# Retuned interleaving rates for the background adaLN modulation work across the attention output, w_out and FFN up-projection phases

A Trainium2 kernel in Tile, reviewed for correctness before it was run.

## The reference

~~~python
import math
import jax, jax.numpy as jnp
from jax import lax
import numpy as np
D_MODEL = 2048
BATCH = 1
SEQ = 256
DEPTH = 1
CONV_CH = 1024
CONV_KERNEL = 31
N_HEADS = 8
HEAD_DIM = 128
ATTN_WIDTH = N_HEADS * HEAD_DIM
ROT_DIM = HEAD_DIM // 4
ROPE_THETA = 500000.0
MOBA_BLOCK = 256
MOBA_TOPK = 3
Q_CHUNK = 64
N_BRANCH = 2
D_FF = 5632
FFN_CONV = 3
LN_EPS = 1e-5
DEEPNORM_ALPHA = (2.0 * DEPTH) ** 0.25
DEEPNORM_BETA = (8.0 * DEPTH) ** -0.25
IN_SPLITS = [2 * CONV_CH,
             2 * CONV_CH + ATTN_WIDTH,
             2 * CONV_CH + 2 * ATTN_WIDTH,
             2 * CONV_CH + 3 * ATTN_WIDTH]
IN_COLS = 2 * CONV_CH + 3 * ATTN_WIDTH + N_BRANCH * D_MODEL
kernel_name = "hybrid_conformer_moba_convffn_deepnorm_adaln"
def layer_norm(x, g, b):
    xf = x.astype(jnp.float32)
    mu = xf.mean(-1, keepdims=True)
    var = jnp.square(xf - mu).mean(-1, keepdims=True)
    return ((xf - mu) * lax.rsqrt(var + LN_EPS)).astype(x.dtype) * g + b
def causal_depthwise_conv(x, w, b):
    k = w.shape[0]
    xp = jnp.pad(x, ((0, 0), (k - 1, 0), (0, 0)))
    y = lax.conv_general_dilated(xp, w[:, None, :].astype(x.dtype), window_strides=(1,), padding="VALID",
                                 dimension_numbers=("NWC", "WIO", "NWC"),
                                 feature_group_count=x.shape[-1])
    return y + b
def rope_tables(seq_len, dtype):
    pos = jnp.arange(seq_len, dtype=jnp.float32)
    inv_freq = ROPE_THETA ** (-jnp.arange(0, ROT_DIM, 2, dtype=jnp.float32) / ROT_DIM)
    ang = pos[:, None] * inv_freq[None, :]
    return jnp.cos(ang).astype(dtype), jnp.sin(ang).astype(dtype)
def apply_partial_rope(x, cos, sin):
    half = ROT_DIM // 2
    x1, x2, rest = x[..., :half], x[..., half:ROT_DIM], x[..., ROT_DIM:]
    c = cos[None, :, None, :]
    s = sin[None, :, None, :]
    return jnp.concatenate([x1 * c - x2 * s, x1 * s + x2 * c, rest], axis=-1)
def moba_attention(q, k, v):
    b, h, s, dh = q.shape
    sp = -(-s // MOBA_BLOCK) * MOBA_BLOCK
    pad = ((0, 0), (0, 0), (0, sp - s), (0, 0))
    q, k, v = jnp.pad(q, pad), jnp.pad(k, pad), jnp.pad(v, pad)
    nb = sp // MOBA_BLOCK
    ks = min(MOBA_TOPK, nb)
    kb = k.reshape(b, h, nb, MOBA_BLOCK, dh)
    vb = v.reshape(b, h, nb, MOBA_BLOCK, dh)
    k_mean = kb.astype(jnp.float32).mean(axis=3)
    gate = jnp.einsum("bhsd,bhnd->bhsn", q.astype(jnp.float32), k_mean)
    q_block = jnp.arange(sp) // MOBA_BLOCK
    fully_past = jnp.arange(nb)[None, :] < q_block[:, None]
    gate = jnp.where(fully_past, gate, -jnp.inf)
    _, sel = lax.top_k(gate, ks)
    n_chunks = sp // Q_CHUNK
    q_c = q.reshape(b, h, n_chunks, Q_CHUNK, dh).transpose(2, 0, 1, 3, 4)
    sel_c = sel.reshape(b, h, n_chunks, Q_CHUNK, ks).transpose(2, 0, 1, 3, 4)
    gather_blocks = jax.vmap(jax.vmap(lambda blocks, idx: blocks[idx]))
    scale = HEAD_DIM ** -0.5
    def chunk_attend(args):
        ci, qc, selc = args
        q_start = ci * Q_CHUNK
        blk = q_start // MOBA_BLOCK
        q_pos = q_start + jnp.arange(Q_CHUNK)
        k_sel = gather_blocks(kb, selc)
        v_sel = gather_blocks(vb, selc)
        k_own = lax.dynamic_index_in_dim(kb, blk, axis=2, keepdims=False)
        v_own = lax.dynamic_index_in_dim(vb, blk, axis=2, keepdims=False)
        s_sel = jnp.einsum("bhqd,bhqntd->bhqnt", qc, k_sel,
                           preferred_element_type=jnp.float32).reshape(b, h, Q_CHUNK, ks * MOBA_BLOCK) * scale
        s_own = jnp.einsum("bhqd,bhtd->bhqt", qc, k_own, preferred_element_type=jnp.float32) * scale
        sel_ok = jnp.repeat(jnp.arange(ks) < blk, MOBA_BLOCK)
        own_ok = (blk * MOBA_BLOCK + jnp.arange(MOBA_BLOCK))[None, :] <= q_pos[:, None]
        logits = jnp.concatenate([jnp.where(sel_ok, s_sel, -jnp.inf),
                                  jnp.where(own_ok, s_own, -jnp.inf)], axis=-1)
        p = jax.nn.softmax(logits, axis=-1).astype(v.dtype)
        p_sel = p[..., :ks * MOBA_BLOCK].reshape(b, h, Q_CHUNK, ks, MOBA_BLOCK)
        p_own = p[..., ks * MOBA_BLOCK:]
        return (jnp.einsum("bhqnt,bhqntd->bhqd", p_sel, v_sel)
                + jnp.einsum("bhqt,bhtd->bhqd", p_own, v_own))
    out = lax.map(chunk_attend, (jnp.arange(n_chunks), q_c, sel_c))
    out = out.transpose(1, 2, 0, 3, 4).reshape(b, h, sp, dh)
    return out[:, :, :s]
def token_mixer(u, cos, sin, w_in, conv_dw_w, conv_dw_b, conv_ln_g, conv_ln_b,
                w_conv_out, b_conv_out, w_attn_out, w_out):
    b, s, _ = u.shape
    proj = u @ w_in
    glu_in, q, k, v, gate_logits = jnp.split(proj, IN_SPLITS, axis=-1)
    a_lin, a_gate = jnp.split(glu_in, 2, axis=-1)
    hc = a_lin * jax.nn.sigmoid(a_gate)
    hc = causal_depthwise_conv(hc, conv_dw_w, conv_dw_b)
    hc = jax.nn.silu(layer_norm(hc, conv_ln_g, conv_ln_b))
    y_conv = hc @ w_conv_out + b_conv_out
    q = apply_partial_rope(q.reshape(b, s, N_HEADS, HEAD_DIM), cos, sin).transpose(0, 2, 1, 3)
    k = apply_partial_rope(k.reshape(b, s, N_HEADS, HEAD_DIM), cos, sin).transpose(0, 2, 1, 3)
    v = v.reshape(b, s, N_HEADS, HEAD_DIM).transpose(0, 2, 1, 3)
    o = moba_attention(q, k, v).transpose(0, 2, 1, 3).reshape(b, s, ATTN_WIDTH)
    y_attn = o @ w_attn_out
    g_conv, g_attn = jnp.split(jax.nn.sigmoid(gate_logits), N_BRANCH, axis=-1)
    return (g_conv * y_conv + g_attn * y_attn) @ w_out
def conv_ffn(u, w_up, ffn_dw_w, ffn_dw_b, w_down):
    hid = u @ w_up
    a, val = jnp.split(hid, 2, axis=-1)
    a = causal_depthwise_conv(a, ffn_dw_w, ffn_dw_b)
    return (jax.nn.silu(a) * val) @ w_down
def setup_inputs(seed: int = 0) -> dict:
    key = jax.random.key(seed)
    ks = jax.random.split(key, 24)
    f32 = jnp.float32
    L = DEPTH
    def nrm(k, shape, scale):
        return jax.random.normal(k, shape, f32) * scale
    return {
        "x": nrm(ks[0], (BATCH, SEQ, D_MODEL), 1.0),
        "c": nrm(ks[1], (BATCH, D_MODEL), 1.0),
        "w_ada": nrm(ks[2], (L, D_MODEL, 6 * D_MODEL), 0.1 * D_MODEL ** -0.5),
        "b_ada": nrm(ks[3], (L, 6 * D_MODEL), 0.02),
        "w_in": nrm(ks[4], (L, D_MODEL, IN_COLS), D_MODEL ** -0.5),
        "conv_dw_w": nrm(ks[5], (L, CONV_KERNEL, CONV_CH), CONV_KERNEL ** -0.5),
        "conv_dw_b": nrm(ks[6], (L, CONV_CH), 0.02),
        "conv_ln_g": 1.0 + nrm(ks[7], (L, CONV_CH), 0.02),
        "conv_ln_b": nrm(ks[8], (L, CONV_CH), 0.02),
        "w_conv_out": nrm(ks[9], (L, CONV_CH, D_MODEL), CONV_CH ** -0.5),
        "b_conv_out": nrm(ks[10], (L, D_MODEL), 0.02),
        "w_attn_out": nrm(ks[11], (L, ATTN_WIDTH, D_MODEL), ATTN_WIDTH ** -0.5),
        "w_out": nrm(ks[12], (L, D_MODEL, D_MODEL), D_MODEL ** -0.5 * DEEPNORM_BETA),
        "ln1_g": 1.0 + nrm(ks[13], (L, D_MODEL), 0.02),
        "ln1_b": nrm(ks[14], (L, D_MODEL), 0.02),
        "w_up": nrm(ks[15], (L, D_MODEL, 2 * D_FF), D_MODEL ** -0.5),
        "ffn_dw_w": nrm(ks[16], (L, FFN_CONV, D_FF), FFN_CONV ** -0.5),
        "ffn_dw_b": nrm(ks[17], (L, D_FF), 0.02),
        "w_down": nrm(ks[18], (L, D_FF, D_MODEL), D_FF ** -0.5 * DEEPNORM_BETA),
        "ln2_g": 1.0 + nrm(ks[19], (L, D_MODEL), 0.02),
        "ln2_b": nrm(ks[20], (L, D_MODEL), 0.02),
    }
def reference(x, c, w_ada, b_ada, w_in, conv_dw_w, conv_dw_b, conv_ln_g, conv_ln_b,
              w_conv_out, b_conv_out, w_attn_out, w_out, ln1_g, ln1_b,
              w_up, ffn_dw_w, ffn_dw_b, w_down, ln2_g, ln2_b):
    cos, sin = rope_tables(x.shape[1], x.dtype)
    c_act = jax.nn.silu(c)
    for l in range(DEPTH):
        mod = c_act @ w_ada[l] + b_ada[l]
        shift1, scale1, gate1, shift2, scale2, gate2 = jnp.split(mod[:, None, :], 6, axis=-1)
        u = x * (1 + scale1) + shift1
        y = token_mixer(u, cos, sin, w_in[l], conv_dw_w[l], conv_dw_b[l], conv_ln_g[l], conv_ln_b[l],
                        w_conv_out[l], b_conv_out[l], w_attn_out[l], w_out[l])
        x = layer_norm(DEEPNORM_ALPHA * x + (1 + gate1) * y, ln1_g[l], ln1_b[l])
        u = x * (1 + scale2) + shift2
        y = conv_ffn(u, w_up[l], ffn_dw_w[l], ffn_dw_b[l], w_down[l])
        x = layer_norm(DEEPNORM_ALPHA * x + (1 + gate2) * y, ln2_g[l], ln2_b[l])
    return x
_first_inputs = setup_inputs
def setup_inputs(seed=0):
    import zlib
    import numpy as np
    out = dict(_first_inputs(seed))
    spreads = {}
    factors = {'b_ada': 3.487,
     'conv_dw_b': 7.624,
     'conv_ln_g': 8.0,
     'conv_ln_b': 8.0,
     'b_conv_out': 8.0,
     'ffn_dw_b': 8.0,
     'ln2_g': 2.915,
     'ln2_b': 2.87}
    for name, (base, spread) in spreads.items():
        noise = np.random.default_rng([zlib.crc32(name.encode()), seed]).standard_normal(out[name].shape)
        drawn = base * np.exp(spread * noise) if base else spread * noise
        out[name] = __import__('jax').numpy.asarray(drawn.astype(out[name].dtype))
    for name, factor in factors.items():
        out[name] = (out[name] * factor).astype(out[name].dtype)
    return out
_narrow_inputs = setup_inputs
def setup_inputs(seed=0):
    out = dict(_narrow_inputs(seed))
    wider = {'conv_ln_g': 3.68, 'conv_ln_b': 3.77, 'ln2_g': 3.27, 'ln2_b': 3.28}
    for name, times in wider.items():
        mean = out[name].mean()
        out[name] = (mean + times * (out[name] - mean)).astype(out[name].dtype)
    return out
_drawn_inputs = setup_inputs
def setup_inputs(seed=0):
    import zlib
    import numpy as np
    out = dict(_drawn_inputs(seed))
    spreads = {}
    factors = {}
    for name, (base, spread) in spreads.items():
        noise = np.random.default_rng([zlib.crc32(name.encode()), seed]).standard_normal(out[name].shape)
        drawn = base * np.exp(spread * noise) if base else spread * noise
        out[name] = __import__('jax').numpy.asarray(drawn.astype(out[name].dtype))
    for name, factor in factors.items():
        out[name] = (out[name] * factor).astype(out[name].dtype)
    return out
~~~

## The kernel before

This version passed the check below.

~~~python
from collections import deque
from contextlib import ExitStack
import concourse.bass as bass
import concourse.tile as tile
from concourse import mybir
from concourse._compat import with_exitstack
F32 = mybir.dt.float32
F32R = mybir.dt.float32r
AF = mybir.ActivationFunctionType
OP = mybir.AluOpType
AX = mybir.AxisListType
PSUM = bass.MemoryType.PSUM
D = 2048
S = 256
KT = D // 128
CC = 1024
CT = CC // 128
CK = 31
H = 8
HD = 128
ROT = 32
FF = 5632
FT = FF // 128
EPS = 1e-5
ALPHA = 2.0 ** 0.25
QSCALE = HD ** -0.5
NEG = -1e30
@with_exitstack
def layer_kernel(ctx: ExitStack, tc: tile.TileContext, x, c, w_ada, b_ada, w_in, conv_dw_w, conv_dw_b,
                 conv_ln_g, conv_ln_b, w_conv_out, b_conv_out, w_attn_out, w_out, ln1_g, ln1_b,
                 w_up, ffn_dw_w, ffn_dw_b, w_down, ln2_g, ln2_b, k_ident, k_mask, k_rope, out):
    nc = tc.nc
    x = x[0]
    w_ada, b_ada, w_in, w_conv_out, w_attn_out, w_out, w_up, w_down = (
        t[0] for t in (w_ada, b_ada, w_in, w_conv_out, w_attn_out, w_out, w_up, w_down))
    conv_dw_w, ffn_dw_w = conv_dw_w[0], ffn_dw_w[0]
    ln2_g, ln2_b = ln2_g[0], ln2_b[0]
    cst = ctx.enter_context(tc.tile_pool(name="cst", bufs=1))
    big = ctx.enter_context(tc.tile_pool(name="big", bufs=1))
    st = ctx.enter_context(tc.tile_pool(name="st", bufs=5))
    wk = ctx.enter_context(tc.tile_pool(name="wk", bufs=2))
    ps = ctx.enter_context(tc.tile_pool(name="ps", bufs=2, space=PSUM))
    def pst(name, tag="m"):
        return ps.tile([128, 512], F32, tag=tag, name=name, bufs=6 if tag == "a" else 2)
    def slot(i, shape, dt, name):
        return big.tile(shape, dt, tag=f"h{i}", name=name)
    def traced():
        return nc.cur_bb.bb.instructions
    def order(a, b):
        tc.add_manual_dep(b, a.name, mybir.DependencyInfo(mybir.DependencyClass.NoSync, mybir.DependencyReason.DATA),
                          reason="issue order")
    lazy = set()
    def idle(op):
        lazy.add(op.ins.name)
    def keep_order(start, engines=(mybir.EngineType.DVE, mybir.EngineType.Activation)):
        last = {}
        for ins in list(traced())[start:]:
            if ins.engine in engines:
                if ins.engine in last:
                    order(last[ins.engine], ins)
                last[ins.engine] = ins
        return last
    def wide(i, dt, name):
        return [slot(i + j, [128, 8, 256], dt, f"{name}{j}") for j in range(2)]
    ident = cst.tile([128, 128], F32, name="ident")
    rows = slot(13, [128, 6, 128], F32, "rows")
    nc.scalar.dma_start(rows[0:16, 0], c.rearrange("o (r p) -> (o r) p", p=128))
    nc.scalar.dma_start(ident, k_ident)
    nc.scalar.dma_start(rows[0:96, 1], b_ada.rearrange("(r p) -> r p", p=128))
    xr = [slot(i, [128, D], F32, f"xr{i}") for i in (11, 16)]
    def load_x(a, b):
        prev = [i for i in traced() if i.engine == mybir.EngineType.SP][-1]
        for t in range(2):
            op = nc.sync.dma_start(xr[t][:, a * 128:b * 128], x[t * 128:(t + 1) * 128, a * 128:b * 128])
            order(prev, op.ins)
    def columns(name, i, n):
        p = pst(name + "_ps")
        nc.tensor.transpose(p[:, :n], rows[:n, i], ident[:n, :n])
        t = cst.tile([128, n], F32, name=name)
        return t, p[:, :n]
    def vec(ap):
        return ap.rearrange("o (r p) -> (o r) p", p=128)
    ccol, p = columns("ccol", 0, 16)
    nc.scalar.activation(ccol, p, AF.Silu)
    bada, p = columns("bada", 1, 96)
    nc.scalar.copy(bada, p)
    ones = cst.tile([128, 128], F32, name="ones")
    nc.gpsimd.memset(ones, 1.0)
    mask = cst.tile([128, 256], F32, name="mask")
    ropec = cst.tile([128, 256], F32, name="ropec")
    ropes = cst.tile([128, 256], F32, name="ropes")
    rows2 = wk.tile([44, 128], F32, name="rows2", bufs=1)
    def load_vectors():
        prev = [i for i in traced() if i.engine == mybir.EngineType.SP][-1]
        def put(dst, src):
            nc.gpsimd.dma_start(dst, src)
        r0 = 0
        for ap, n in ((conv_dw_b, 8), (conv_ln_g, 8), (conv_ln_b, 8), (b_conv_out, 16), (ln1_g, 16), (ln1_b, 16),
                      (ffn_dw_b, 44)):
            put(rows[r0:r0 + n, 2], vec(ap))
            r0 += n
        cwr = conv_dw_w.rearrange("k (r p) -> (k r) p", p=128)
        fwr = ffn_dw_w.rearrange("k (r p) -> (k r) p", p=128)
        put(rows[:, 3], cwr[:128])
        put(rows[:120, 4], cwr[128:])
        put(rows[:88, 5], fwr[:88])
        put(rows2, fwr[88:])
        put(mask, k_mask)
        put(ropec, k_rope[0])
        put(ropes, k_rope[1])
    xT = wide(0, F32, "xT")
    def turn_x(a, b, late=False):
        for k in range(a, b, 2):
            p = pst("px", "m")
            for j in range(2):
                for t in range(2):
                    op = nc.tensor.transpose(p[:, j * 256 + t * 128:j * 256 + t * 128 + 128],
                                             xr[t][:, (k + j) * 128:(k + j + 1) * 128], ident)
                    if late:
                        idle(op)
            nc.scalar.copy(xT[k // 8][:, k % 8:k % 8 + 2], p.rearrange("p (a b) -> p a b", a=2))
    def cwcol(k, t):
        i = k * CT + t
        return cw[i // 128][:, i % 128:i % 128 + 1]
    def fwcol(k, t):
        i = k * FT + t
        return fw[i // 88][:, i % 88:i % 88 + 1]
    mod = cst.tile([128, 96], F32, name="mod")
    ada_done = [0]
    pieces, spare, EA = [0], [0], 1
    LZ = 99
    later = []
    quiet = [False]
    cap = [9]
    def ada(cols, done, n=None):
        n = n or 1024 // len(cols)
        piece = pieces[0]
        pieces[0] += 1
        w = n * len(cols)
        m = 1024 // w
        acc_all = wk.tile([128, 1024], F32, tag="acc", name="acc", bufs=2)
        acc = acc_all[:, :w]
        row = cols[0] >= 5 * D
        if row:
            nc.gpsimd.memset(acc, 0.0)
            nc.gpsimd.dma_start(acc[0:1], b_ada[cols[0]:cols[0] + n].rearrange("(o n) -> o n", o=1))
        for k0 in range(0, KT, m):
            if piece < EA:
                raw = slot((8, 9, 10, 12, 14, 15)[spare[0] % 6], [128, 1024], F32, "araw")
                spare[0] += 1
            else:
                raw = st.tile([128, 1024], F32, tag="raw", name="araw")
            for j in range(m):
                src = w_ada[(k0 + j) * 128:(k0 + j + 1) * 128]
                if len(cols) == 2:
                    src = src[:, cols[0]:cols[0] + 4096].rearrange("p (a b) -> p a b", a=2)[:, :, :n]
                    nc.sync.dma_start(raw[:, j * w:(j + 1) * w].rearrange("p (a b) -> p a b", a=2), src)
                else:
                    nc.sync.dma_start(raw[:, j * w:(j + 1) * w], src[:, cols[0]:cols[0] + n])
            for j in range(m):
                k = k0 + j
                r = raw[:, j * w:(j + 1) * w]
                if not cols[0]:
                    h = acc_all[:, (k % 2) * 512:(k % 2) * 512 + 512]
                    if k < 2:
                        nc.vector.tensor_scalar(h, r, ccol[:, k:k + 1], None, OP.mult)
                    else:
                        nc.vector.scalar_tensor_tensor(h, r, ccol[:, k:k + 1], h, OP.mult, OP.add)
                    if k == KT - 1:
                        nc.vector.tensor_tensor(acc, acc, h, OP.add)
                elif k == 0 and not row:
                    nc.scalar.activation(acc, r, AF.Copy, scale=ccol[:, 0:1])
                else:
                    op = nc.vector.scalar_tensor_tensor(acc, r, ccol[:, k:k + 1], acc, OP.mult, OP.add)
                    if ada_done[0] >= LZ:
                        idle(op)
            yield 1.15 if k0 else 0.1
        later.append([3, lambda: done(acc, cols, n)])
        ada_done[0] += 1
        yield 0.3
    def to_columns(acc, cols, n, quick=False):
        w = n * len(cols)
        red = wk.tile([128, 8], F32, tag="red", name="red")
        junk = wk.tile([128, 128], F32, tag="junk", name="junk", bufs=1)
        for b in range(w // 512):
            p = pst("pa")
            for i in range(4):
                j = b * 4 + i
                nc.tensor.transpose(p[:, i * 128:(i + 1) * 128], acc[:, j * 128:(j + 1) * 128], ident)
            if quick:
                nc.vector.tensor_reduce(red[:, b * 4:b * 4 + 4], p.rearrange("p (a b) -> p a b", a=4), AX.X, OP.add)
            else:
                for i in range(4):
                    j = b * 4 + i
                    nc.scalar.activation(junk, p[:, i * 128:(i + 1) * 128], AF.Copy, accum_out=red[:, j:j + 1])
        m = n // 128
        for i, c0 in enumerate(cols):
            a = c0 // 128
            if (a // 16) % 3 == 0:
                nc.vector.tensor_tensor(mod[:, a:a + m], red[:, i * m:(i + 1) * m], bada[:, a:a + m], OP.add)
            else:
                nc.vector.scalar_tensor_tensor(mod[:, a:a + m], red[:, i * m:(i + 1) * m], 1.0, bada[:, a:a + m],
                                               OP.add, OP.add)
    uh, ul = wide(2, F32R, "uh"), wide(4, F32R, "ul")
    def split(hi, lo, src, tmp=None):
        nc.scalar.copy(hi, src)
        nc.vector.tensor_tensor(lo, src, hi.bitcast(F32), OP.subtract)
    def make_u(acc, cols, n):
        start = len(traced())
        to_columns(acc, cols, n, True)
        if not cols[0]:
            ready.append(chunk(in_src(0)[:128], 1024, True))
        for k in range(cols[0] // 128, cols[0] // 128 + n // 128):
            h, j = divmod(k, 8)
            t = wk.tile([128, 256], F32, tag="t", bufs=4, name="u")
            sc, sh = mod[:, 16 + k:17 + k], mod[:, k:k + 1]
            nc.scalar.activation(t, xT[h][:, j], AF.Identity, bias=sh, scale=sc)
            split(uh[h][:, j], ul[h][:, j], t)
        if not cols[0]:
            for ins in keep_order(start).values():
                head.enter_context(tc.issue_after(ins))
    ready, head = [], ExitStack()
    gate2 = []
    ada_q = deque()
    bg_q = deque()
    att_q = deque()
    for i in range(2):
        ada_q.append(ada([i * 256, D + i * 256], make_u, 256))
    for i in range(1, 4):
        ada_q.append(ada([i * 512, D + i * 512], make_u))
    g1 = cst.tile([128, 16], F32, name="g1")
    def make_g1(acc, cols, n):
        to_columns(acc, cols, n)
        a = cols[0] // 128
        nc.vector.tensor_scalar(g1[:, a - 32:a - 24], mod[:, a:a + 8], 1.0 / ALPHA, None, OP.mult)
    for i in range(2):
        ada_q.append(ada([2 * D + i * 1024], make_g1))
    u2h, u2l, after_ln1 = [], [], []
    def make_u2(acc, cols, n):
        to_columns(acc, cols, n)
        k0 = (cols[0] - 3 * D) // 128
        u2_cols(k0)
        after_ln1.append(k0)
        if normed[0] > k0:
            u2_tiles(k0, min(4, normed[0] - k0))
    x1 = []
    def x1_tokens():
        x1.extend(slot((8, 10)[t], [128, D], F32, f"x1_{t}") for t in range(2))
        for k in range(0, KT, 2):
            for j in range(2):
                h, i = divmod(k + j, 8)
                idle(nc.scalar.activation(xT[h][:, i], xT[h][:, i], AF.Identity, bias=l1b[:, k + j:k + j + 1],
                                     scale=l1g[:, k + j:k + j + 1]))
            yield 0.3
        yield 1.0
        for k in range(0, KT, 2):
            p = pst("px1")
            for t in range(2):
                for j in range(2):
                    nc.tensor.transpose(p[:, t * 256 + j * 128:t * 256 + j * 128 + 128],
                                        xT[(k + j) // 8][:, (k + j) % 8, t * 128:(t + 1) * 128], ident)
            for t in range(2):
                nc.scalar.copy(x1[t][:, k * 128:k * 128 + 256], p[:, t * 256:t * 256 + 256])
            yield 0.5
    normed = [0]
    us = cst.tile([128, 16], F32, name="us")
    ub = cst.tile([128, 16], F32, name="ub")
    def u2_cols(k0):
        ks = slice(k0, k0 + 4)
        t2, s2 = mod[:, 48 + k0:52 + k0], mod[:, 64 + k0:68 + k0]
        nc.vector.tensor_tensor(us[:, ks], l1g[:, ks], s2, OP.mult)
        nc.vector.tensor_tensor(ub[:, ks], l1b[:, ks], s2, OP.mult)
        nc.vector.tensor_tensor(ub[:, ks], ub[:, ks], t2, OP.add)
    def u2_tiles(k0, n=4):
        for k in range(k0, k0 + n):
            h, j = divmod(k, 8)
            t = wk.tile([128, 256], F32, tag="t", bufs=4, name="u2")
            if k < 2:
                nc.scalar.activation(u2h[h][:, j], xT[h][:, j], AF.Identity, bias=ub[:, k:k + 1], scale=us[:, k:k + 1])
                nc.scalar.activation(t, xT[h][:, j], AF.Identity, bias=ub[:, k:k + 1], scale=us[:, k:k + 1])
                nc.vector.tensor_tensor(u2l[h][:, j], t, u2h[h][:, j].bitcast(F32), OP.subtract)
                continue
            nc.scalar.activation(t, xT[h][:, j], AF.Identity, bias=ub[:, k:k + 1], scale=us[:, k:k + 1])
            split(u2h[h][:, j], u2l[h][:, j], t)
        if k0 + n == KT:
            bg_q.append(x1_tokens())
    for i in range(4):
        ada_q.append(ada([3 * D + i * 512, 4 * D + i * 512], make_u2))
    for i in range(2):
        ada_q.append(ada([5 * D + i * 1024], lambda acc, cols, n: gate2.append(acc)))
    def drain(q):
        while q:
            for _ in q[0]:
                pass
            q.popleft()
    def ada_until(n):
        while ada_done[0] < n:
            if next(ada_q[0], None) is None:
                ada_q.popleft()
        finish(ada_done[0] - n)
    def finish(keep=0):
        while len(later) > keep:
            later.pop(0)[1]()
    def tick():
        for e in later:
            e[0] -= 1
        while later and later[0][0] <= 0:
            later.pop(0)[1]()
    class Rate:
        def __init__(self):
            self.left = 0.0
        def step(self, q, amount):
            self.left += amount
            while q and self.left > 0:
                r = next(q[0], None)
                if r is None:
                    q.popleft()
                else:
                    self.left -= r
            if not q:
                self.left = 0.0
    rates = {"ada": 0.0, "bg": 0.0, "att": 0.7}
    r_ada, r_bg, r_att = Rate(), Rate(), Rate()
    def chunk(src, width, two=False):
        n = src.shape[0] // 128
        raw = st.tile([128, 1024], F32, tag="raw", name="wraw")[:, :n * width]
        if n > 1:
            nc.sync.dma_start(raw.rearrange("p (j c) -> p j c", j=n), src.rearrange("(j p) c -> p j c", j=n))
        elif two:
            nc.sync.dma_start(raw.rearrange("p (a b) -> p a b", a=2), src)
        else:
            nc.sync.dma_start(raw, src)
        if not quiet[0]:
            tick()
        wh = st.tile([128, 1024], F32R, tag="wh", name="wh", bufs=3)[:, :n * width]
        wl = st.tile([128, 1024], F32R, tag="wl", name="wl", bufs=3)[:, :n * width]
        nc.scalar.copy(wh, raw)
        nc.vector.tensor_tensor(wl, raw, wh.bitcast(F32), OP.subtract)
        if ada_done[0] < cap[0] and not quiet[0]:
            r_ada.step(ada_q, rates["ada"])
        r_att.step(att_q, rates["att"])
        r_bg.step(bg_q, rates["bg"])
        return wh, wl
    def feat(banks, part, wh, wl, ah, al, first, last):
        for i in range(len(banks) * part, len(banks) * (part + 1)):
            o = banks[i // 2][:, (i % 2) * 256:(i % 2) * 256 + 256]
            cs = slice(i * 128, (i + 1) * 128)
            nc.tensor.matmul(o, wh[:, cs], ah, start=first and i % 2 == 0, stop=False, skip_group_check=True)
            nc.tensor.matmul(o, wh[:, cs], al, start=False, stop=False, skip_group_check=True)
            nc.tensor.matmul(o, wl[:, cs], ah, start=False, stop=last, skip_group_check=True)
    def toks(banks, part, wh, wl, ah, al, first, last):
        ts = slice(part * 128, (part + 1) * 128)
        m, width = len(banks) // 2, wh.shape[1]
        for n in range(m):
            cs = slice(n * 512, min((n + 1) * 512, width))
            o = banks[part * m + n][:, :cs.stop - cs.start]
            nc.tensor.matmul(o, ah[:, ts], wh[:, cs], start=first, stop=False)
            nc.tensor.matmul(o, al[:, ts], wh[:, cs], start=False, stop=False)
            nc.tensor.matmul(o, ah[:, ts], wl[:, cs], start=False, stop=last)
    def group(rows, src, ah, al, fn, two=False, tags="aaaa", need=None, ready=(), hold=0, width=None):
        banks = [pst(f"acc{i}{t}", t) for i, t in enumerate(tags)]
        held, width = [], width or 256 * len(tags)
        ready, n = list(ready), 1024 // width
        for k in range(rows[0], rows[-1] + 1, n):
            for j in range(k, k + n):
                if need:
                    need(j)
            w = ready.pop(0) if ready else chunk(src[k * 128:(k + n) * 128], width, two)
            for j in range(n):
                cs = slice(j * width, (j + 1) * width)
                held.append((w[0][:, cs], w[1][:, cs], ah(k + j), al(k + j), k + j == rows[0],
                             k + j == rows[-1]))
            if k == rows[0] and len(rows) > 1 or rows[-1] - hold < k + n - 1 < rows[-1]:
                continue
            start = len(traced())
            for part in range(2):
                for h in held:
                    fn(banks, part, *h)
            if hold and k + n > rows[-1]:
                keep_order(start, (mybir.EngineType.PE,))
            held = []
        return banks
    lin = slot(6, [128, 8, 256], F32, "lin")
    gat = slot(7, [128, 8, 256], F32, "gat")
    qk = [slot(8, [128, 8, 256], F32, "q"), slot(9, [128, 8, 256], F32, "k")]
    v = slot(10, [128, 2, 1024], F32, "v")
    hcs = []
    gates = [None, None]
    def flat(t):
        return t.rearrange("p a b -> p (a b)")
    def in_src(g):
        if g < 2:
            return w_in[:, :2 * CC].rearrange("k (a b) -> k a b", a=2)[:, :, g * 512:(g + 1) * 512]
        return w_in[:, g * 1024:(g + 1) * 1024]
    def store(g):
        if g < 2:
            return [flat(lin)[:, g * 1024:g * 1024 + 512], flat(lin)[:, g * 1024 + 512:g * 1024 + 1024],
                    flat(gat)[:, g * 1024:g * 1024 + 512], flat(gat)[:, g * 1024 + 512:g * 1024 + 1024]]
        if g < 4:
            return [flat(qk[g - 2])[:, i * 512:(i + 1) * 512] for i in range(4)]
        if g == 4:
            return [flat(v)[:, i * 512:(i + 1) * 512] for i in range(4)]
        i, j = divmod(g - 5, 2)
        if gates[i] is None:
            gates[i] = wide((14, 12)[i], F32, f"g{'ab'[i]}")
        return [flat(gates[i][j])[:, b * 512:(b + 1) * 512] for b in range(4)]
    def uk(t):
        return lambda k: t[k // 8][:, k % 8]
    seen = set()
    def in_item(g, k0, k1):
        banks = group(list(range(k0, k1)), in_src(g), uk(uh), uk(ul), toks if g == 4 else feat, two=g < 2,
                      need=lambda k: ada_until(1 if k < 2 else k // 4 + 2), ready=ready)
        dst = store(g)
        last = k1 == KT
        with tc.high_priority():
            for i in range(4):
                if g in seen:
                    nc.vector.tensor_tensor(dst[i], banks[i], dst[i], OP.add)
                else:
                    nc.scalar.copy(dst[i], banks[i])
        if last and g >= 5:
            for i in range(4):
                nc.scalar.activation(dst[i], dst[i], AF.Sigmoid)
        seen.add(g)
        if last:
            if g < 2:
                if not hcs:
                    hcs.append(slot(11, [128, 8, 286], F32, "hc"))
                    nc.vector.memset(hcs[0][:, :, 0:30], 0.0)
                hc = hcs[0]
                a = slice(g * 4, g * 4 + 4)
                nc.scalar.activation(gat[:, a], gat[:, a], AF.Sigmoid)
                nc.vector.tensor_tensor(hc[:, a, 30:286], lin[:, a], gat[:, a], OP.mult)
                bg_q.append(conv(g))
                if g == 1:
                    bg_q.append(conv_norm())
            elif g < 4:
                att_q.append(rope(g - 2))
            elif g == 4:
                att_q.append(attention())
    cacc, chi = [None], []
    pr = wk.tile([128, 2, 2, 256], F32, name="pr", bufs=1)
    def conv(g):
        hc = hcs[0]
        if g == 0:
            cacc[0] = slot(16, [128, 8, 256], F32, "cacc")
        for c0 in (g * 4, g * 4 + 2):
            o = cacc[0][:, c0:c0 + 2]
            for k in range(CK):
                if c0 == 6 and k == CK - 10:
                    quiet[0] = True
                if k == 0:
                    for i in range(2):
                        nc.scalar.activation(o[:, i], hc[:, c0 + i, 0:256], AF.Identity, bias=cb[:, c0 + i:c0 + i + 1],
                                             scale=cwcol(0, c0 + i))
                    continue
                for i in range(2):
                    src, w = hc[:, c0 + i, k:k + 256], cwcol(k, c0 + i)
                    if k % 6 == 0:
                        nc.vector.scalar_tensor_tensor(o[:, i], src, w, o[:, i], OP.mult, OP.add)
                    else:
                        nc.scalar.activation(pr[:, k % 2, i], src, AF.Copy, scale=w)
                if k % 6:
                    nc.vector.tensor_tensor(o, o, pr[:, k % 2], OP.add)
                yield 0.65
    def conv_norm():
        a = cacc[0]
        pm = pst("pm")
        for t in range(CT):
            nc.tensor.matmul(pm[:, :256], ones, a[:, t], start=t == 0, stop=t == CT - 1)
        mean, rstd = pr[:, 0, 0], pr[:, 0, 1]
        nc.scalar.activation(mean, pm[:, :256], AF.Copy, scale=1.0 / CC)
        yield 0.8
        pv = pst("pv")
        sq = slot(7, [128, 8, 256], F32, "sq")
        CN = 4
        for t in range(0, CT, CN):
            ts = slice(t, t + CN)
            nc.vector.tensor_tensor(a[:, ts], a[:, ts], mean[:, None, :].to_broadcast([128, CN, 256]), OP.subtract)
            nc.scalar.activation(sq[:, ts], a[:, ts], AF.Square)
            for j in range(t, t + CN):
                nc.tensor.matmul(pv[:, :256], ones, sq[:, j], start=j == 0, stop=j == CT - 1)
        nc.scalar.activation(mean[:, 0:1], sq[:, 7, 0:1], AF.Sqrt)
        yield 2.7
        nc.vector.tensor_scalar(rstd, pv[:, :256], 1.0 / CC, EPS, OP.mult, OP.add)
        nc.scalar.activation(rstd, rstd, AF.Sqrt)
        yield 0.8
        nc.vector.reciprocal(rstd, rstd)
        yield 2.5
        chi.append(slot(7, [128, 8, 256], F32R, "chi"))
        chi.append(slot(8, [128, 8, 256], F32R, "clo"))
        for t, n in ((0, 1), (1, 1), (2, 2), (4, 2), (6, 2)):
            ts = slice(t, t + n)
            nc.vector.tensor_tensor(a[:, ts], a[:, ts], rstd[:, None, :].to_broadcast([128, n, 256]), OP.mult)
            for j in range(t, t + n):
                nc.scalar.activation(a[:, j], a[:, j], AF.Silu, bias=clb[:, j:j + 1], scale=clg[:, j:j + 1])
            split(chi[0][:, ts], chi[1][:, ts], a[:, ts])
        yield 5.6
        quiet[0] = False
    rps = []
    def rope(i):
        t = qk[i]
        if not rps:
            rps.append(slot(6, [128, 2, 2, 2, 256], F32, "rp"))
        rp = rps[0][:, i]
        for j in range(4):
            a = j * 32
            nc.gpsimd.dma_start(rp[a:a + 32, 0], t[0:32, 2 * j:2 * j + 2])
            nc.gpsimd.dma_start(rp[a:a + 16, 1], t[16:32, 2 * j:2 * j + 2])
            nc.gpsimd.dma_start(rp[a + 16:a + 32, 1], t[0:16, 2 * j:2 * j + 2])
        yield 0.1
        nc.vector.tensor_tensor(rp[:, 0], rp[:, 0], ropec[:, None, :].to_broadcast([128, 2, 256]), OP.mult)
        nc.vector.tensor_tensor(rp[:, 1], rp[:, 1], ropes[:, None, :].to_broadcast([128, 2, 256]), OP.mult)
        nc.vector.tensor_tensor(rp[:, 0], rp[:, 0], rp[:, 1], OP.add)
        for j in range(4):
            nc.gpsimd.dma_start(t[0:32, 2 * j:2 * j + 2], rp[j * 32:j * 32 + 32, 0])
        yield 1.8
    oh = []
    def attention():
        q, k = qk
        pp = slot(7, [128, 5, 384], F32, "pp")
        oh.append(slot(6, [128, 8, 256], F32R, "ohi"))
        def head(h):
            s01 = pst("s01")
            s0, s1 = s01[:, 0:128], s01[:, 128:384]
            nc.tensor.matmul(s0, q[:, h, 0:128], k[:, h, 0:128], start=True, stop=True)
            nc.tensor.matmul(s1, q[:, h, 128:256], k[:, h], start=True, stop=True)
            p = pp[:, h % 2]
            nc.vector.tensor_tensor(p[:, 0:128], s0, mask[:, 128:256], OP.add)
            nc.vector.tensor_tensor(p[:, 128:384], s1, mask, OP.add)
            mx = wk.tile([128, 6], F32, tag="mx", name="mx")
            nc.vector.tensor_reduce(mx[:, 0:1], p[:, 0:128], AX.X, OP.max)
            nc.vector.tensor_reduce(mx[:, 1:2], p[:, 128:384], AX.X, OP.max)
            nc.vector.tensor_scalar(mx[:, 2:4], mx[:, 0:2], -QSCALE, None, OP.mult)
            rg = (p[:, 0:128], p[:, 128:384])
            for i in range(2):
                nc.scalar.activation(rg[i], rg[i], AF.Exp, bias=mx[:, 2 + i:3 + i], scale=QSCALE,
                                     accum_out=mx[:, 4 + i:5 + i])
            nc.vector.reciprocal(mx[:, 4:6], mx[:, 4:6])
            for i in range(2):
                nc.scalar.activation(rg[i], rg[i], AF.Copy, scale=mx[:, 4 + i:5 + i])
        def turn(h):
            tp = pst("tp")
            for a in range(3):
                nc.tensor.transpose(tp[:, a * 128:(a + 1) * 128], pp[:, h % 2, a * 128:(a + 1) * 128], ident)
            nc.scalar.copy(pp[:, 2 + h % 3], tp[:, :384])
        def tail(h):
            pt = pp[:, 2 + h % 3]
            o = pst("po")
            hs = slice(h * 128, (h + 1) * 128)
            nc.tensor.matmul(o[:, :256], v[:, 0, hs], pt[:, 0:256], start=True, stop=False, skip_group_check=True)
            nc.tensor.matmul(o[:, 128:256], v[:, 1, hs], pt[:, 256:384], start=False, stop=True,
                             skip_group_check=True)
            split(oh[0][:, h], q[:, h], o[:, :256])
        for h in range(H + 2):
            if h < H:
                head(h)
                yield 1.2
            if 0 < h <= H:
                turn(h - 1)
                yield 0.2
            if h > 1:
                tail(h - 2)
                yield 0.2
        oh.append(slot(9, [128, 8, 256], F32R, "olo"))
        for i in range(4):
            cs = slice(i * 512, (i + 1) * 512)
            nc.vector.tensor_copy(flat(oh[1])[:, cs], flat(q)[:, cs])
    ra0 = 1.0
    G0 = 4
    ra, rb = 0.35, 1.5
    items = [(g, 0, 2, 1.0, 0.0) for g in range(G0)] + [(g, 2, 4, ra0, 0.0) for g in range(G0)]
    items += [(g, 0, 4, ra0, 0.0) for g in range(G0, 9)]
    items += [(0, 4, 8, ra0, 0.0), (1, 4, 8, ra0, 0.0), (2, 4, 12, ra0, 0.0), (3, 4, 12, ra0, 0.0),
              (0, 8, KT, ra0, 0.0), (1, 8, KT, ra, rb), (2, 12, KT, ra, rb), (3, 12, KT, ra, rb)]
    items += [(g, 4, KT, ra, rb) for g in range(4, 9)]
    for _ in range(8):
        next(ada_q[0])
    load_x(0, 4)
    turn_x(0, 4)
    ada_until(1)
    plan = {}
    for i, n in enumerate((5, 4, 6)):
        plan.setdefault(n, []).append(lambda i=i: load_x(4 * i + 4, 4 * i + 8))
    plan.setdefault(6, []).append(load_vectors)
    for i, n in enumerate((8, 11, 12)):
        plan.setdefault(n, []).append(lambda i=i: turn_x(4 * i + 4, 4 * i + 8, True))
    for i, (g, k0, k1, ra, rb) in enumerate(items):
        rates["ada"], rates["bg"] = ra, rb
        in_item(g, k0, k1)
        head.close()
        ready.clear()
        for f in plan.get(i, ()):
            f()
        if i == 12:
            vecs, p = columns("vecs", 2, 116)
            nc.scalar.copy(vecs, p)
            cb, clg, clb, bco, l1g, l1b, fb = (vecs[:, a:b] for a, b in
                                               ((0, 8), (8, 16), (16, 24), (24, 40), (40, 56), (56, 72), (72, 116)))
            cw = []
            for i, n in ((3, 128), (4, 120)):
                t, p = columns(f"cw{i}", i, n)
                nc.scalar.copy(t, p)
                cw.append(t)
            fw0, p = columns("fw0", 5, 88)
            nc.scalar.copy(fw0, p)
            p = pst("fw1_ps")
            nc.tensor.transpose(p[:, :44], rows2, ident[:44, :44])
            fw1 = cst.tile([128, 44], F32, name="fw1")
            nc.scalar.copy(fw1, p[:, :44])
            fw = [fw0, fw1]
    drain(att_q)
    rates["ada"] = 0.1
    ga, gb = gates
    for g in range(2):
        banks = group(list(range(8)), w_attn_out[:, g * 1024:(g + 1) * 1024], lambda k: oh[0][:, k],
                      lambda k: oh[1][:, k], feat)
        for i in range(4):
            b = flat(gb[g])[:, i * 512:(i + 1) * 512]
            nc.vector.tensor_tensor(b, banks[i], b, OP.mult)
    rates["ada"] = 0.5
    mh, ml = wide(2, F32R, "mh"), wide(4, F32R, "ml")
    for g in range(2):
        src = w_conv_out[:, g * 1024:(g + 1) * 1024]
        banks = group(list(range(8)), src, lambda k: chi[0][:, k], lambda k: chi[1][:, k], feat)
        for i in range(4):
            cs = slice(i * 512, (i + 1) * 512)
            a, b = flat(ga[g])[:, cs], flat(gb[g])[:, cs]
            for j in range(2):
                t = 2 * i + j
                nc.vector.scalar_tensor_tensor(ga[g][:, t], banks[i][:, j * 256:j * 256 + 256],
                                               bco[:, g * 8 + t:g * 8 + t + 1], ga[g][:, t], OP.add, OP.mult)
            nc.vector.tensor_tensor(a, a, b, OP.add)
            split(flat(mh[g])[:, cs], flat(ml[g])[:, cs], a)
    ln1 = slot(9, [128, 4, 256], F32, "ln1")
    m0, la, lb, lc = (ln1[:, i] for i in range(4))
    def stats(t):
        d = xT[t // 8][:, t % 8]
        sq = wk.tile([128, 256], F32, tag="t", bufs=4, name="sq1")
        nc.scalar.activation(sq, d, AF.Square)
        nc.tensor.matmul(stat[0], ones, d, start=t == 0, stop=t == KT - 1, skip_group_check=True)
        nc.tensor.matmul(stat[1], ones, sq, start=False, stop=t == KT - 1, skip_group_check=True)
        return sq
    def ln1_tiles():
        for t in range(8):
            nc.vector.tensor_tensor(xT[0][:, t], xT[0][:, t], m0, OP.subtract)
            stats(t)
            yield 0.34
    up_src = w_up.rearrange("k (a b) -> k a b", a=2)
    NB = 9
    rates["bg"] = 0.5
    rates["ada"] = 0.9
    cuts = (0, 8, 12, 16)
    for t0, t1 in zip(cuts, cuts[1:]):
        nt = t1 - t0
        if t1 == 16:
            rates["ada"] = 0.6
        banks = group(list(range(KT)), w_out[:, t0 * 128:t1 * 128], uk(mh), uk(ml), feat, tags="a" * (nt // 2),
                      hold=4 if t1 == 16 else 0)
        if t1 == 16:
            rates["ada"] = 0.0
            for k in range(3):
                src = up_src[k * 128:(k + 1) * 128, :, 0:512]
                ready.append(chunk(src, 1024, True))
            zone = len(traced())
        for i in range(nt):
            t = t0 + i
            d = xT[t // 8][:, t % 8]
            nc.vector.scalar_tensor_tensor(d, banks[i // 2][:, (i % 2) * 256:(i % 2) * 256 + 256], g1[:, t:t + 1], d,
                                           OP.mult, OP.add)
        if t0 == 0:
            pm = pst("pm0")
            for t in range(2):
                nc.tensor.matmul(pm[:, :256], ones, xT[0][:, t], start=t == 0, stop=t == 1)
            nc.scalar.activation(m0, pm[:, :256], AF.Copy, scale=1.0 / 256)
            for h in range(2):
                nc.vector.tensor_tensor(xT[1][:, h * 4:h * 4 + 4], xT[1][:, h * 4:h * 4 + 4],
                                        m0[:, None, :].to_broadcast([128, 4, 256]), OP.subtract)
            pms = pst("pms")
            stat = [pms[:, :256], pms[:, 256:]]
            bg_q.append(ln1_tiles())
        else:
            for t in range(t0, t1):
                sq = stats(t)
        if t0 == 8:
            nc.scalar.activation(lc[:, 0:1], sq[:, 0:1], AF.Sqrt)
            ada_until(NB)
            drain(bg_q)
    def norm(k, n, center):
        o = xT[k // 8][:, k % 8:k % 8 + n]
        op = nc.vector.tensor_tensor(o, o, (lc if center else la)[:, None, :].to_broadcast([128, n, 256]),
                                     OP.subtract if center else OP.mult)
        if k >= 2:
            idle(op)
    def norm_rest():
        for k in range(2, KT):
            norm(k, 1, True)
            norm(k, 1, False)
            if k // 4 * 4 in after_ln1:
                u2_tiles(k, 1)
            normed[0] = k + 1
            yield 1.0
    def normed_until(k):
        while normed[0] <= k:
            next(rest)
    nc.scalar.activation(lb, stat[0], AF.Square, scale=1.0 / D)
    nc.vector.tensor_scalar(la, stat[1], 1.0 / D, EPS / ALPHA ** 2, OP.mult, OP.add)
    nc.scalar.activation(lc, stat[0], AF.Copy, scale=1.0 / D)
    nc.vector.tensor_tensor(la, la, lb, OP.subtract)
    nc.scalar.activation(la, la, AF.Sqrt)
    norm(0, 2, True)
    nc.vector.reciprocal(la, la)
    norm(0, 1, False)
    norm(1, 1, False)
    u2h += wide(14, F32R, "u2h")
    u2l += wide(12, F32R, "u2l")
    u2_tiles(0, 2)
    last = keep_order(zone)
    normed[0] = 2
    after = ExitStack()
    for ins in last.values():
        after.enter_context(tc.issue_after(ins))
    rest = norm_rest()
    bg_q.append(rest)
    NP = 7
    free = [2, 3, 4, 5, 6, 7, 9, 11, 16]
    pslots, hslots = free[:NP], free[NP:] + free[:NP] + [0, 1]
    part, hid = {}, []
    hist = []
    def up_need(k):
        normed_until(k)
        ada_until(max(NB, k // 4 + 8))
    def up_item(g, k0, k1):
        src = up_src[:, :, g * 512:(g + 1) * 512]
        banks = group(list(range(k0, k1)), src, uk(u2h), uk(u2l), feat, two=True, tags=("aaaa", "aamm")[len(hist) % 2],
                      need=up_need, ready=() if hist else ready)
        hist.append(g)
        fresh = g not in part
        if k1 < KT or not fresh:
            if fresh:
                part[g] = slot(pslots[g], [128, 8, 256], F32, "part")
            p = part[g]
            for i in range(4):
                pc = flat(p)[:, i * 512:(i + 1) * 512]
                if fresh:
                    nc.scalar.copy(pc, banks[i])
                else:
                    nc.vector.tensor_tensor(pc, banks[i], pc, OP.add)
        if k1 < KT:
            return
        hid.append(slot(hslots[g], [128, 8, 256], F32R, "hid"))
        for i in range(4):
            f = g * 4 + i
            a, val = (banks[j // 2][:, (j % 2) * 256:(j % 2) * 256 + 256] if fresh else p[:, j] for j in (i, i + 4))
            t = wk.tile([128, 256], F32, tag="t", bufs=4, name="ffa")
            nc.scalar.activation(t, a, AF.Identity, bias=fb[:, f:f + 1], scale=fwcol(2, f))
            nc.vector.scalar_tensor_tensor(t[:, 1:256], a[:, 0:255], fwcol(1, f), t[:, 1:256], OP.mult, OP.add)
            nc.vector.scalar_tensor_tensor(t[:, 2:256], a[:, 0:254], fwcol(0, f), t[:, 2:256], OP.mult, OP.add)
            nc.scalar.activation(t, t, AF.Silu)
            nc.vector.tensor_tensor(t, t, val, OP.mult)
            split(hid[g][:, i], hid[g][:, 4 + i], t)
    cap[0] = 99
    rates["bg"] = 0.5
    fitems = [(g, 0, 8) for g in range(NP)]
    fitems += [(g, 8 if g < NP else 0, KT) for g in range(FT // 4)]
    for i, it in enumerate(fitems):
        rates["ada"] = 0.9 if ada_done[0] < 11 else 0.35 if i < 2 * NP else 0.35
        up_item(*it)
        after.close()
        rates["bg"] = 0.3
    drain(bg_q)
    lrows = [slot(i, [128, D], F32, n) for i, n in ((14, "l2g"), (15, "l2b"))]
    for r, src in zip(lrows, (ln2_g, ln2_b)):
        nc.gpsimd.dma_start(r, bass.AP(tensor=src.tensor, offset=src.offset, ap=[[0, 128], [1, D]]))
    l2g, l2b = lrows
    g2row = slot(12, [128, D], F32, "g2row")
    inv = cst.tile([128, 1], F32, name="inv")
    nc.vector.memset(inv, 1.0 / ALPHA)
    def gate_row(k):
        if k != FT - 8:
            return
        drain(ada_q)
        finish()
        for i in range(4):
            p = pst("pg")
            nc.tensor.matmul(p, ones, gate2[i // 2][:, (i % 2) * 512:(i % 2) * 512 + 512], start=True, stop=True)
            nc.scalar.activation(g2row[:, i * 512:i * 512 + 512], p, AF.Identity, bias=inv, scale=1.0 / ALPHA)
    def finish_rows(t):
        mv = cst.tile([128, nc.vector.BN_AGGR_DIM], F32, name=f"mv{t}")
        nc.vector.bn_aggr(mv, bst[t])
        rs = cst.tile([128, 1], F32, name=f"rs{t}")
        nc.vector.tensor_scalar(rs, mv[:, 1:2], EPS / ALPHA ** 2, None, OP.add)
        nc.scalar.activation(rs, rs, AF.Sqrt)
        start = len(traced())
        edge = (0, 1024, 2048) if t == 0 else (0, 1152, 1728, 2048)
        for cs in map(slice, edge, edge[1:]):
            nc.vector.scalar_tensor_tensor(x1[t][:, cs], x1[t][:, cs], mv[:, 0:1], l2g[:, cs], OP.subtract, OP.mult)
            if t == 0 and cs.start == 0:
                continue
            if cs.stop == edge[1 if t else 2]:
                nc.vector.reciprocal(rs, rs)
            for ds in (cs,) if t else map(slice, edge, edge[1:]):
                nc.vector.scalar_tensor_tensor(x1[t][:, ds], x1[t][:, ds], rs, l2b[:, ds], OP.mult, OP.add)
                nc.sync.dma_start(out[0, t * 128:(t + 1) * 128, ds], x1[t][:, ds])
        if t:
            keep_order(start, (mybir.EngineType.DVE,))
    C2 = 1792
    rates["ada"] = 0.35
    nst = [0, 0]
    bst = [cst.tile([128, 4 if C2 == 1536 else 5, nc.vector.BN_STATS_DIM], F32, name=f"bst{t}") for t in range(2)]
    for g, (c0, c1) in enumerate(((0, 1024), (1024, C2), (C2, 2048))):
        banks = group(list(range(FT)), w_down[:, c0:c1], lambda k: hid[k // 4][:, k % 4],
                      lambda k: hid[k // 4][:, 4 + k % 4], toks, tags=("aaaa", "mm" if C2 == 1536 else "mmaa", "aa")[g], width=c1 - c0,
                      hold=12 if g == 2 else 0,
                      need=None if g else gate_row)
        if g == 0:
            yt = slot(13, [128, 4, 512], F32, "yt")
        m = len(banks) // 2
        for t in range(2):
            for n in range(m):
                cs = slice(c0 + n * 512, min(c0 + (n + 1) * 512, c1))
                y = yt[:, 2 * t + n, :cs.stop - cs.start]
                nc.vector.tensor_tensor(y, banks[m * t + n][:, :cs.stop - cs.start], g2row[:, cs], OP.mult)
                nc.vector.tensor_tensor(x1[t][:, cs], x1[t][:, cs], y, OP.add)
                nc.vector.bn_stats(bst[t][:, nst[t]], x1[t][:, cs])
                nst[t] += 1
            if g == 2:
                finish_rows(t)
    for engine, w in ((mybir.EngineType.DVE, 8), (mybir.EngineType.Activation, 2),
                      (mybir.EngineType.PE, 1)):
        seq = [i for i in traced() if i.engine == engine]
        for n, i in enumerate(seq):
            if w and n >= w and i.name in lazy:
                order(seq[n - w], i)
_INS = ['x', 'c', 'w_ada', 'b_ada', 'w_in', 'conv_dw_w', 'conv_dw_b', 'conv_ln_g', 'conv_ln_b',
        'w_conv_out', 'b_conv_out', 'w_attn_out', 'w_out', 'ln1_g', 'ln1_b',
        'w_up', 'ffn_dw_w', 'ffn_dw_b', 'w_down', 'ln2_g', 'ln2_b']
_OUTS = [((1, 256, 2048), 'float32')]
def _constants():
    import numpy as np
    pos = np.arange(S, dtype=np.float32)
    inv = np.float32(500000.0) ** (-np.arange(0, ROT, 2, dtype=np.float32) / np.float32(ROT))
    ang = (pos[:, None] * inv[None, :].astype(np.float32)).astype(np.float32)
    cos, sin = np.cos(ang).T, np.sin(ang).T
    rope = np.stack([np.concatenate([cos, cos] * 4), np.concatenate([-sin, sin] * 4)]).astype(np.float32)
    mask = np.zeros((128, 256), np.float32)
    mask[:, 128:] = np.where(np.arange(128)[None, :] <= np.arange(128)[:, None], 0.0, NEG)
    return {"k_ident": np.eye(128, dtype=np.float32), "k_mask": mask, "k_rope": rope}
def kernel(**inputs):
    import numpy as _np
    import concourse.bacc as _bacc
    import concourse.tile as _tile
    from concourse import mybir as _mybir
    from concourse.bass_utils import run_bass_kernel_spmd as _run
    nc = _bacc.Bacc("TRN2", target_bir_lowering=False, num_devices=1)
    consts = _constants()
    arrays, args = {}, []
    for name in _INS + list(consts):
        a = _np.ascontiguousarray(inputs[name] if name in inputs else consts[name])
        arrays[f"in_{name}_dram"] = a
        args.append(nc.dram_tensor(f"in_{name}_dram", a.shape, _mybir.dt.from_np(a.dtype), kind="ExternalInput").ap())
    for i, (shape, dtype) in enumerate(_OUTS):
        dt = _mybir.dt.from_np(_np.dtype(dtype))
        args.append(nc.dram_tensor(f"out_{i}_dram", shape, dt, kind="ExternalOutput").ap())
    with _tile.TileContext(nc, schedule_with_timeline_sim=True) as tc:
        layer_kernel(tc, *args)
    r = _run(nc, [arrays], core_ids=[0])
    return r.results[0]["out_0_dram"]
~~~

## The change

The adaLN modulation vectors are produced by background generators that advance a little with every weight chunk, paced by `rates["ada"]`. This version smooths that pace. It does more of the work during the attention output projection (0.35 instead of 0.1), less during `w_out` (0.75 instead of 0.9), and less during the first FFN up-projection items (0.62 instead of 0.9). The aim is to spread the `w_ada` DMA and VectorE load more evenly, so that the last shift/scale pieces arrive about when the second half of the up-projection needs them.

~~~diff
--- before.py
+++ after.py
@@ -609,9 +609,9 @@
             fw1 = cst.tile([128, 44], F32, name="fw1")
             nc.scalar.copy(fw1, p[:, :44])
             fw = [fw0, fw1]
     drain(att_q)
-    rates["ada"] = 0.1
+    rates["ada"] = 0.35
     ga, gb = gates
     for g in range(2):
         banks = group(list(range(8)), w_attn_out[:, g * 1024:(g + 1) * 1024], lambda k: oh[0][:, k],
                       lambda k: oh[1][:, k], feat)
@@ -648,9 +648,9 @@
             yield 0.34
     up_src = w_up.rearrange("k (a b) -> k a b", a=2)
     NB = 9
     rates["bg"] = 0.5
-    rates["ada"] = 0.9
+    rates["ada"] = 0.75
     cuts = (0, 8, 12, 16)
     for t0, t1 in zip(cuts, cuts[1:]):
         nt = t1 - t0
         if t1 == 16:
@@ -763,9 +763,9 @@
     rates["bg"] = 0.5
     fitems = [(g, 0, 8) for g in range(NP)]
     fitems += [(g, 8 if g < NP else 0, KT) for g in range(FT // 4)]
     for i, it in enumerate(fitems):
-        rates["ada"] = 0.9 if ada_done[0] < 11 else 0.35 if i < 2 * NP else 0.35
+        rates["ada"] = 0.62 if ada_done[0] < 11 else 0.35
         up_item(*it)
         after.close()
         rates["bg"] = 0.3
     drain(bg_q)
~~~

## The check

The check is the build for the chip, then a run in the instruction-level simulator with its race detector on. The run must end, and the outputs must be finite and agree with the reference within bounds. The ways it can end:

A. it passes
B. a data race: two accesses to the same memory (SBUF, PSUM or DRAM) that nothing orders, a PSUM bank conflict among them
C. a semaphore race: a wait that different increments can meet, or an increment or clear that is not ordered with a wait and can change what the wait sees
D. deadlock or hang: instructions wait on each other for ever, whether the build finds the cycle, the simulator stops, or the run times out
E. NaN or inf turns up in an output or on the way
F. wrong values: finite, but they differ from the reference by more than the check allows
G. a read of memory that was never written or still holds another tile's data, or an access out of bounds
H. the build refuses the kernel: no space, an operand or instruction that the hardware rules do not allow, or a check of the builder such as low-precision accumulation
I. the chip stops the program with an error

## The review, before the run

Only pacing changes. No shape, operand or formula differs, so the risk lies in where each piece's `done` callback is traced relative to its consumers and to the PSUM tags.

**Checked and found safe**
- Everything up to `drain(att_q)` is unchanged. By hand count, `ada_done` is 6 there and piece 6 is at about step 10 of 17.
- `g1` has no explicit guard before the first `w_out` epilogue. Columns 0–7 (piece 5) are finished during the `in_item` phase. Piece 6 now ends about three chunks into the `w_conv_out` phase, and its callback runs three ticks later, so `g1` is written before it is read.
- In `w_out`, piece 7 now ends near chunk 15 of the first group, and `make_u2(0)` runs in the second group. `pms` holds one "m" bank and `pa` uses the other. `ada_until(NB)` brings the count to 9 as before, and `cap[0] = 9` stops it there.
- `u2_tiles` coverage: the direct `u2_tiles(0, 2)` takes columns 0 and 1; of the others, `make_u2` takes `k0..normed-1` (at most four) and `norm_rest` takes the rest. `x1_tokens` is appended exactly once.
- `xT` slots 0 and 1 return as `hid[9]` and `hid[10]`. `x1_tokens` ends around item 10, well before item 16.
- `acc` has two buffers, and each piece is consumed before the piece two later starts.
- Numerics are unchanged: every accumulation keeps its order.

**Least trusted: the up-projection with `rates["ada"] = 0.62`**

Pieces 9 and 10 each cost 0.1 + 15·1.15 + 0.3 = 17.65. Piece 10 reaches its done step after 17.65 + 17.35 = 35.0 units.

Item 0 makes 5 chunks, since three come from `ready`. Items 1–6 make 8 each, so 53 chunks precede item 7. `Rate.left` starts at about −0.4, and can never be above 0 here.

- Before: 0.9·n − 0.8 > 35 gives n = 40. `make_u2` for k0 = 12 is traced at about chunk 43, inside item 5. That item covers k = 0–7 and does not need those columns.
- After: 0.62·n − 0.4 > 35 gives n = 58, which is the k = 12 chunk of item 7, `(0, 8, KT)`. Even from `left` = 0, n is 57. The callback therefore runs from `up_need(12)`: `ada_until(max(NB, k // 4 + 8))` asks for 11 and `finish(0)` calls `make_u2` there, in the middle of the group.

Item 7 has `len(hist) == 7`, so `("aaaa", "aamm")[len(hist) % 2]` selects "aamm". The group owns both buffers of tag "m" (`bufs=6 if tag == "a" else 2`). Their first matmuls are traced at k = 9, because k = 8 is held back.

At k = 12, `to_columns` takes `p = pst("pa")`, also tag "m", and writes it after those banks. The resulting cycle is:
1. `pa` needs an "m" bank, so `acc2m` or `acc3m` must be released.
2. They are released only after the evacuation that follows the matmuls for k = 12..15.
3. Those matmuls read `u2h`/`u2l` columns 12..15, written by `u2_tiles(12, 4)`.
4. `u2_tiles` needs `us`/`ub`, which need `mod`, then `red`, then `pa`.

There is no spare bank. The PSUM page of the Trainium skill gives eight banks per partition, and 6 + 2 uses them all. First writes within a tag keep code order, so `pa` cannot move ahead of the accumulators.

To escape, the callback must be traced by the tick of chunk 55 (k = 9), so piece 10 must end by chunk 52. That needs a rate of about 0.68. A one-step miscount of `left` does not bridge the gap.

Scheduling should find no ready instruction and report the slot deadlock at build.

Chances: A 7%, B 1%, C 1%, D 86%, E 1%, F 1%, G 2%, H 1%, I 0%.

Forecast: D

## The result

The version deadlocked.

~~~text
DeadlockException: Deadlock detected!
Tile l2g_14151 (needed by I-14153, InstDMACopy from kernel.py::774) is waiting for a slot of tag 'h14' of pool 'big' (bufs=1); all of that tag's slots are held by u2h0_7971.
Tile acc_11851 (needed by I-11852, InstMemset from kernel.py::145) is waiting for a slot of tag 'acc' (without tag= or offset=, a tile's tag is its name) of pool 'wk' (bufs=2); all of that tag's slots are held by acc_10070, acc_9072.
Tile l2b_14152 (needed by I-14154, InstDMACopy from kernel.py::774) is waiting for a slot of tag 'h15' of pool 'big' (bufs=1); all of that tag's slots are held by u2h1_7972.
Tile pa_10025 (needed by I-10026, InstMatmult from kernel.py::189) is waiting for a slot of tag 'm' of pool 'ps' (bufs=2); all of that tag's slots are held by acc2m_9895, acc3m_9896.
Tile wh_10176 (needed by I-10178, InstTensorCopy from kernel.py::337) is waiting for a slot of tag 'wh' (without tag= or offset=, a tile's tag is its name) of pool 'st' (bufs=3); all of that tag's slots are held by wh_10066, wh_10109, wh_10141.
Tile araw_10352 (needed by I-10353, InstDMACopy from kernel.py::159) is waiting for a slot of tag 'raw' of pool 'st' (bufs=5); all of that tag's slots are held by wraw_10174, wraw_10250, wraw_10258, wraw_10314, wraw_10346.
If the tiles on a line above must be live at the same time, raise bufs= for their tag or give some of them another tag.
  line 865, in kernel: with _tile.TileContext(nc, schedule_with_timeline_sim=True) as tc:
~~~

## The repair

A later version passed the same check. Against the failing version:

~~~diff
--- before.py
+++ after.py
@@ -764,7 +764,7 @@
     fitems = [(g, 0, 8) for g in range(NP)]
     fitems += [(g, 8 if g < NP else 0, KT) for g in range(FT // 4)]
     for i, it in enumerate(fitems):
-        rates["ada"] = 0.62 if ada_done[0] < 11 else 0.35
+        rates["ada"] = 0.72 if ada_done[0] < 11 else 0.35
         up_item(*it)
         after.close()
         rates["bg"] = 0.3
~~~

## Why

**Fault.** The new pace lets the callback for the last shift/scale piece land inside a `group` that already owns both "m" banks. That same group also needs the callback's result.

**Pace.** `rates["ada"] = 0.62 if ada_done[0] < 11 else 0.35` drives pieces 9 and 10 during the up-projection.
- Each piece charges 0.1 + 15·1.15 + 0.3 = 17.65, so piece 10 reaches its done step once 35.0 units are spent.
- `Rate.step` leaves `left` at or below 0 and above −1.15. At 0.62 the done step therefore needs 57 to 59 chunks.
- Item 0 makes 5 chunks (three come from `ready`) and items 1–6 make 48. Chunk 58 is therefore k = 12 of item 7, `(0, 8, KT)`.
- So `up_need(12)` runs `ada_until(11)`, whose `finish` calls `make_u2` at that point.

**Code order.** Item 7 has `len(hist) == 7`, hence "aamm". `acc2m_9895` and `acc3m_9896` come first, written from k = 9 onward. `pa_10025` comes later, from `to_columns`.

**The ids confirm the place.** Tiles and instructions share one numbering.
- After `pa_10025`, the rest of `to_columns` takes 10026–10044, `u2_cols` takes 10045–10047 and `u2_tiles(12, 4)` takes 10048–10063.
- The raw tile and its DMA take 10064 and 10065. `wh_10066` is then exactly the k = 12 chunk. Had the callback run from `tick()`, `wh` would have been 10064.
- `wl`, the copy and the subtract follow, and then `acc_10070`, which is piece 11.
- Continuing the count gives `wh_10109` for k = 13, `wh_10141` for k = 14 and `wh_10176` for k = 15.

**The cycle.**
1. `pa_10025` waits for an "m" bank, and the earlier `acc2m` and `acc3m` hold both.
2. Those are released only after the evacuation add that follows the group, which needs the matmuls of k = 12..15.
3. Those matmuls read `u2h`/`u2l` columns 12..15, written by `u2_tiles` from `us`/`ub`, `mod` and `red`. All of these come after `pa`.

**The other message lines are downstream.**
- `wh_10176` waits on three stalled weight tiles.
- `raw` backs up behind it.
- `acc_9072` (piece 10) cannot be transposed, and `acc_10070` waits for `gate_row`, so `acc_11851` has no slot.
- `u2h0` and `u2h1` still have readers, so `l2g` and `l2b` wait.

**Why the earlier version passed.** At 0.9 the review's count puts the callback near chunk 43, in item 5. That group is also "aamm", but it covers k = 0–7. Its banks drain without columns 12..15, so `pa` only waits.

**Repair.** The one changed line sets 0.72. Piece 10 then finishes at chunk 49 to 51, and the third following `tick()` runs the callback at chunk 52 to 54. Chunks 52 and 53 belong to item 6, which is "aaaa". Chunk 54 is k = 8 of item 7, before any matmul there writes an "m" bank. `pa` therefore precedes the holders in code order.

The 0.35 and 0.75 settings remain in the passing version, so neither is enough to cause the deadlock. They also move where the callbacks of pieces 6 and 7 are traced, but they enter the chunk count above only through the starting `left`.

The repair removes this cycle for this schedule, but nothing in the code enforces it. A pace that finishes piece 10 after chunk 52 would bring it back; with `left` near −0.4 that is below about 0.68. A structural cure would be to call `up_need(k1 - 1)` in `up_item` before `group(...)`, so that the callback precedes the banks (not run).

**Not settled.** The exact starting `left` is not shown. Neither is whether `ada_until` made the final step itself or only ran the pending callback. Both give the same place.

## On a chip

No program reaches a chip, because the deadlock exception is raised when the scheduling context closes during the build. The code splits "a" and "m" as 6 + 2, and the PSUM page of the Trainium skill gives eight banks per partition, so tag "m" cannot be given a third bank for `pa` without taking one from "a".

## The review in hindsight

The review was right, and the printed tiles match its cycle. The deciding step was turning the rate into a chunk index ("n = 58, which is the k = 12 chunk of item 7") and then reading the tag string for that item. It also explained why 0.9 had been safe: the callback fell in item 5, which "does not need those columns". Its escape bound of about 0.68 agrees with the 0.72 that later passed.

One step is thin. "`Rate.left` starts at about −0.4" is given without a derivation. The loop in `Rate.step` bounds `left` between −1.15 and 0 without simulating the earlier phases. That bound alone gives 57 to 59 chunks at 0.62, and every one of these leads to `up_need(12)`.

## What to carry to other kernels

When background work is paced by a rate, treat a change of rate as a change of code order. Convert it to the trip at which each callback is traced, and check which slots the surrounding group holds there. Where a group fills a tag and later reads the result of a callback that takes a slot of that tag, trace the callback before the group's first write to that tag, or, as the message says, raise `bufs=` or give some of the tiles another tag. A forced "need" inside such a group is a deadlock waiting for slower pacing, so force it before the group's first write.
